# A change to a kernel

A Trainium2 kernel in raw Bass. Each change is traced through the code before it is run; then its result is given, and at the end why.

## The inputs

From the reference program:

~~~python
D_MODEL = 1024
BATCH = 1
SEQ = 512
DEPTH = 2
N_MIXERS = 2
HEAD_DIM = 64
A_Q_HEADS = 12
A_KV_HEADS = 4
A_GROUP = A_Q_HEADS // A_KV_HEADS
WINDOW = 128
BLOCK = 128
SPAN = BLOCK + 2 * WINDOW
B_HEADS = 12
GRID_W = 64
NB_ROWS_MAX = 8
NB_COLS = 16
MEM_HEADS = 4
MEM_LEN = 256
N_BUCKETS = 32
MAX_DISTANCE = 128
D_FF = -(-8 * D_MODEL // (3 * 256)) * 256
RMS_EPS = 1e-6
A_IN = (A_Q_HEADS + 2 * A_KV_HEADS + MEM_HEADS) * HEAD_DIM
B_IN = (3 * B_HEADS + MEM_HEADS) * HEAD_DIM
MIX_WIDTH = (A_Q_HEADS + MEM_HEADS) * HEAD_DIM
NEG = -1e30
DEPTH_2 = 1
DIL_GROUPS = ((128, 1), (512, 4), (2048, 16))
DIL_HEADS_PER_GROUP = 4
N_DIL_HEADS = DIL_HEADS_PER_GROUP * len(DIL_GROUPS)
N_SB_HEADS = 8
DIL_WIDTH = N_DIL_HEADS * HEAD_DIM
DIL_OUT_WIDTH = DIL_HEADS_PER_GROUP * HEAD_DIM
SB_WIDTH = N_SB_HEADS * HEAD_DIM
D_FF_2 = 4 * D_MODEL
NEG_INF = -1e30
IN_COLS = 3 * DIL_WIDTH + 3 * SB_WIDTH + 2 * D_MODEL
_drawn_inputs = setup_inputs
def setup_inputs(seed=0):
    out = dict(first_inputs(seed))
    for name, value in second_inputs(seed + 1).items():
        if name != "x":
            out[name + "_2"] = value
    return out
def setup_inputs(seed=0):
    import zlib
    import numpy as np
    out = dict(_drawn_inputs(seed))
    spreads = {}
    factors = {'sink_a': 8.0,
     'norm_mix_g_2': 8.0,
     'b_gate_2': 8.0,
     'norm_mlp_g_2': 5.097,
     'norm_final_g_2': 2.895}
    for name, (base, spread) in spreads.items():
        noise = np.random.default_rng([zlib.crc32(name.encode()), seed]).standard_normal(out[name].shape)
        drawn = base * np.exp(spread * noise) if base else spread * noise
        out[name] = __import__('jax').numpy.asarray(drawn.astype(out[name].dtype))
    for name, factor in factors.items():
        out[name] = (out[name] * factor).astype(out[name].dtype)
    return out
~~~

## The kernel

This version passes the check below. Parts that the changes do not touch are left out, as marked.

~~~python
import math
from contextlib import ExitStack
import numpy as np
import concourse.bass as bass
from concourse import mybir
P = 128
D = 1024
S = 512
DC = D // P
HD = 64
MEM = 256
FF = 2816
# ... lines 13 to 23 left out
    def __init__(self, tiles, width=S, stair=False):
        self.tiles, self.width, self.stair = tiles, width, stair
    def after(self, k):
        return self.tiles[k][-1][0] + 1
def program(nc, t, out):
# ... lines 29 to 66 left out
    with ExitStack() as ctx:
        at = [(nc.sbuf_base + 31) // 32 * 32]
# ... lines 69 to 85 left out
        K = 1024
# ... lines 87 to 89 left out
        q_buf = place("q_buf", [P, DC, S], F32, low)
# ... lines 91 to 98 left out
        pt_short = place("pt_short", [P, 4, S], F32, low + 28 * K)
# ... lines 100 to 123 left out
        sb_ql = place("sb_ql", [P, 2, S], F32R, at[0])
# ... lines 125 to 129 left out
        pts_short = [pt_short[:, i, :] for i in range(4)]
        sq_sum = place("sq_sum", [P, S])
        rstd = place("rstd", [P, S])
        rstd_mem = place("rstd_mem", [P, MEM])
        col = place("col", [P, 8])
        col_mem = place("col_mem", [P, 2])
        sb_qk = place("sb_qk", [P, 4, S], F32, at[0])
        mk = place("mk", [P, 2, 2, MEM])
# ... lines 138 to 143 left out
        zero_bias = place("zero_bias", [P, MEM])
# ... lines 145 to 148 left out
        sums = place("sums", [P, 4, 2, 4])
# ... lines 150 to 155 left out
        assert at[0] <= nc.sbuf_usable_end, at[0]
        ps = [ctx.enter_context(nc.psum_tensor(f"bank{i}", [P, 512], F32)) for i in range(8)]
# ... lines 158 to 175 left out
        s_ready, s_masked, p_exp = sem("s_ready"), sem("s_masked"), sem("p_exp")
        den_done, rden_done, p_ready = sem("den_done"), sem("rden_done"), sem("p_ready")
        t_ready, pt_copied, pv_done = sem("t_ready"), sem("pt_copied"), sem("pv_done")
        o_hi_done, o_ready = sem("o_hi_done"), sem("o_ready")
# ... lines 180 to 186 left out
        def reordered(layer, dst, src):
            if layer == 0:
                return dst.rearrange("p (q r) -> p r q", q=GRID), src.rearrange("p (r q) -> p r q", q=GRID)
            return dst.rearrange("p (r q) -> p q r", q=GRID), src.rearrange("p (q r) -> p q r", q=GRID)
# ... lines 191 to 194 left out
        def classed(dst, src):
            return dst.rearrange("p (r j) -> p j r", r=4), src.rearrange("p (j r) -> p j r", r=4)
        def unclassed(dst, src):
            return dst.rearrange("p (j r) -> p r j", r=4), src.rearrange("p (r j) -> p r j", r=4)
        def bank_in(phase, i):
            if phase == 2 and i == 7:
                return ps[6]
            return ps[(i + 4) % 8] if phase == 1 else ps[i]
# ... lines 203 to 210 left out
            return ps[new + k] if k < 4 else ps[old + k - 3] if k < 7 else ps[new + (k - 7) % 4]
        def bank_before(st, k):
            if not st.stair or k >= 11:
                return k - 4
            return k - 7
        class Step:
            def __init__(self, pair, pair_no, qtile, pieces, vs, biased, blocks=None, key_rows=None):
                self.pair, self.pair_no, self.qtile, self.pieces, self.vs = pair, pair_no, qtile, pieces, vs
# ... lines 219 to 231 stand in the diff
            steps = []
# ... lines 233 to 239 stand in the diff
                    steps.append(Step(6 + c, 6 + c, i, [both], vs, False))
            return steps
        def window_steps():
            steps = []
            for c in range(6):
# ... lines 245 to 261 stand in the diff
        def grid_steps():
            steps = []
            spans = [(0, 192, 256, ((0, P), (64, P)), (0, 1), (slice(0, 64), slice(0, P))),
                     (64, 256, 0, ((0, P), (P, P)), (1, 2), (slice(0, P), slice(0, P))),
                     (192, 256, 0, ((0, P), (P, P)), (2, 3), (slice(0, P), slice(0, P))),
                     (320, 192, 448, ((0, P), (64, P)), (3, 0), (slice(0, P), slice(64, P)))]
            for c in range(6):
# ... lines 269 to 275 stand in the diff
            return steps + mem_steps(1)
        def dilated_steps():
            steps = []
            for p in range(2):
                for i in range(4):
                    near, own = P * min(i + 1, 2), 32 * (i + 1)
                    width, b0 = near + 2 * own, (0, 192, 576, 1024)[i]
                    lo_t = max(0, i - 1)
                    blocks = [(first, P) for first in range(0, near, P)] + [(near, own), (near + own, own)]
                    both, vs = [], []
                    for half in range(2):
                        r_ = rows(half)
                        scores = [(slice(0, P), 0, near, q_buf[r_, p, P * i:P * i + P],
                                   k2_buf[r_, p, P * lo_t:P * lo_t + near])]
                        of = [v_buf[:, kt, P * p + 64 * half:P * p + 64 * half + 64] for kt in range(lo_t, i + 1)]
                        n = len(of)
                        for g in (1, 2):
                            c = 2 * g + p
                            for r in range(4):
                                cols = slice(32 * r, 32 * r + 32)
                                scores.append((cols, near + own * (g - 1), own,
                                               q_buf[r_, c, P * r + 32 * i:P * r + 32 * i + 32],
                                               k2_buf[r_, c, P * r:P * r + own]))
# ... lines 299 to 305 stand in the diff
        attention = [window_steps(), grid_steps(), dilated_steps()]
        pt_bufs = [pts_short, pts_short, pts_dil]
        S_LAG_T, S_LAG_V = 2, 3
        def prob_of(phase, s, half):
            return probs_short[2 * (s % 3) + half]
        def pt_of(phase, s, half):
            return pt_bufs[phase][2 * (s % 2) + half]
        STICK = {0: (0, 0, 0), 1: (1, 0, 512), 3: (1, 384, 896), 2: (2, 0, 1024)}
# ... lines 314 to 316 left out
        def _(sp):
# ... lines 318 to 322 left out
            def load_x(part):
                cs = slice(2 * part, 2 * part + 2)
# ... lines 325 to 348 left out
        def _(pool):
            nc.gpsimd.memset(ones[:, :], 1.0).then_inc(ones_set, 1)
            nc.gpsimd.memset(raw[:, 1, :P], -1.0).then_inc(consts_set, 1)
            nc.gpsimd.memset(zero_bias[:, :], 0.0).then_inc(consts_set, 1)
# ... lines 353 to 363 left out
            def sum_kept(n, kept, width):
                pool.wait_ge(sq_summed, n)
                for c in range(1, DC):
                    pool.wait_ge(sq_done, DC * n + c + 1)
                    first = kept[:, 0, :] if c == 1 else sq_sum[:, :width]
                    if c > 1:
                        pool.wait_ge(sq_pooled, stat_count(n) + c - 1)
                    nc.gpsimd.tensor_tensor(sq_sum[:, :width], first, kept[:, c, :], ALU.add).then_inc(sq_pooled, 1)
# ... lines 372 to 376 left out
            sum_kept(1, sq_mem, MEM)
            pool.wait_ge(table_out, 16)
            pool.wait_ge(consts_in, 64)
            masked = [0]
            loads = [0, 0, 0, 0]
            def biases(phase):
                before = masked[0]
                through = []
                for st in attention[phase]:
                    masked[0] += 2 * len(st.pieces)
                    if st.biased and st.last:
                        through.append(masked[0])
                ring = 1 if phase == 2 else 2
                for pair in range(len(through)):
                    if pair >= ring or before:
                        pool.wait_ge(s_masked, through[pair - ring] if pair >= ring else before)
                    for half in range(2):
                        h, slot = 2 * pair + half, 2 * (pair % ring) + half
# ... lines 395 to 406 left out
                    if phase == 1:
                        for half in range(2):
# ... lines 409 to 411 left out
                            for dst, src in ((slice(256, 448), slice(64, 256)), (slice(448, 640), slice(0, 192)),
                                             (slice(0, 256), slice(0, 256))):
                                if dst.start == 0:
                                    pool.wait_ge(bias_set, 24 + 3 * (2 * pair + half) + 2)
                                nc.gpsimd.tensor_tensor(bias_grid[:, slot, dst], table_of[:, src],
                                                        grid_masks[:, dst], ALU.add).then_inc(bias_set, 1)
# ... lines 418 to 432 left out
        def _(act):
# ... lines 434 to 450 left out
            def values(groups, read):
                for g, us in enumerate(groups):
# ... lines 453 to 463 left out
            def lead(c, src, dst, gain):
                nc.scalar.activation(dst, src, ACT.Copy, scale=gains[:, gain + c:gain + c + 1]).then_inc(h_hi_done, 1)
            def statistic(n, dst, acc, width=S):
# ... lines 467 to 471 left out
                nc.scalar.activation(dst[:, :width], acc[:, :width], ACT.Ln, bias=eps[:, 0:1],
                                     scale=1.0 / D).then_inc(ln_done, 1)
                act.wait_ge(ln_done, n + 1)
                nc.scalar.activation(dst[:, :width], dst[:, :width], ACT.Exp, scale=-0.5).then_inc(rstd_done, 1)
            def turn_x(layer, c):
                dst, src = reordered(layer, x_moved[:, c, :], xT[:, c, :])
                nc.scalar.copy(dst, src).then_inc(x_turned, 1)
            def read_f(n, f, at_, gain, turned_layer=None):
                def read(k, acc, done):
                    act.wait_ge(unit_done, done)
                    square_streamed(n, k, acc[:, :])
                    if k < 4:
                        nc.scalar.activation(f[:, at_ + k, :], acc[:, :], ACT.Copy,
                                             scale=gains[:, gain + k:gain + k + 1]).then_inc(acc_read_act, 1)
                    if turned_layer is not None and k < 4:
# ... lines 487 to 489 left out
            def leads(n, gain, split):
                for c in range(DC):
                    act.wait_ge(x_ready, n_x[0] - DC + c + 1)
                    lead(c, xT[:, c, :], h_hi[:, c, :], gain)
# ... lines 494 to 499 left out
            def columns(k_at, dst, n):
                def read(k, acc, done):
                    if k == k_at:
                        cols[0] += 1
                        act.wait_ge(col_ready, cols[0])
                        nc.scalar.activation(dst[:, :n], ps[4 * ((side[0] + 1) % 2)][:, :n], ACT.Copy).then_inc(col_read, 1)
                return read
            cols = [0]
            def logs_and_exps():
                act.preload_act_table_set("natural_log_exp_and_others")
# ... lines 510 to 515 stand in the diff
                    act.wait_ge(t_ready, turned[0] + 1)
                    nc.scalar.activation(buf[:, :w], bank_in(phase, 4 + turned[0] % 2)[:, :w],
                                         ACT.Copy).then_inc(pt_copied, 1)
                    turned[0] += 1
            def exps(phase, s, st):
                m = len(st.pieces)
                for half in range(2):
                    act.wait_ge(s_masked, masked[0] + 2 * m - 1 + half)
                    top = low_stat[:, s % 4, half, m - 1:m]
                    for k, both in enumerate(st.pieces):
                        p = both[half]
                        part = prob_of(phase, s, half)[:, p["at"]:p["at"] + p["width"]]
                        nc.scalar.activation(part, part, ACT.Exp, bias=top, scale=-1.0,
                                             accum_out=sums[:, s % 4, half, k:k + 1]).then_inc(p_exp, 1)
                masked[0] += 2 * m
            def copy_output(phase, d, steps, o_hi):
                if not steps[d].last:
                    return
                act.wait_ge(pv_done, pv[0] + d + 1)
                dst, src = o_hi[:, steps[d].pair, :], bank_in(phase, 6 + steps[d].pair_no % 2)[:, :]
                if phase == 2:
                    dst, src = unclassed(dst, src)
                nc.scalar.copy(dst, src).then_inc(o_hi_done, 1)
            def softmax(phase, o_hi, beside=None):
                steps = attention[phase]
                n = len(steps)
                for s in range(n + S_LAG_V):
                    if phase < 2:
# ... lines 544 to 547 left out
                        if 0 <= s - S_LAG_V < n:
                            copy_output(phase, s - S_LAG_V, steps, o_hi)
                    else:
# ... lines 551 to 554 left out
                        if 0 <= s - S_LAG_V < n:
                            copy_output(phase, s - S_LAG_V, steps, o_hi)
# ... lines 557 to 559 left out
            masked, turned, pv = [0], [0], [0]
            logs_and_exps()
            act.wait_ge(gains_in, 16)
            for c in range(DC):
                if c % 2 == 0:
                    act.wait_ge(x_in[c // 2], 16)
                lead(c, xT[:, c, :], h_hi[:, c, :], G_MIX_PRE)
# ... lines 567 to 578 left out
            for c in range(DC):
                lead(c, memT[:, c, :], mh_hi[:, c, :], G_MEM)
                nc.scalar.activation(sq_mem[:, c, :], memT[:, c, :], ACT.Square).then_inc(sq_done, 1)
            def mem_values(layer):
                def read(g, accs):
                    for kt in range(2):
                        nc.scalar.activation(mv[:, layer, kt, :], accs[kt][:, :256], ACT.Copy,
                                             scale=col_mem[:, kt:kt + 1]).then_inc(acc_read_act, 1)
                return read
            def read_values(g, accs, at_=0):
                for kt in range(4):
                    nc.scalar.activation(v_buf[:, kt, 256 * g:256 * g + 256], accs[kt][:, :256], ACT.Copy,
                                         scale=col[:, at_ + kt:at_ + kt + 1]).then_inc(acc_read_act, 1)
            def read_dilated_values(g, accs):
                read_values(g, accs, 4 if g else 0)
            def read_shifted_values(g, accs):
                for kt in range(4):
                    for half in range(2):
                        tile, to = (kt + half, 1 - half) if 0 < kt + half < 4 else (0, half)
                        nc.scalar.activation(v_buf[rows(to), tile, 256 * g:256 * g + 256], accs[kt][rows(half), :256],
                                             ACT.Copy, scale=col[rows(half), kt:kt + 1]).then_inc(acc_read_act, 1)
            def read_gate(k, acc, done):
                p, pair = k // 2 % 2, k // 2
# ... lines 602 to 604 left out
                else:
                    act.wait_ge(prod_done, n_prod[0] + pair + 1)
                    nc.scalar.copy(a_hi[:, pair, :], raw[:, p, :]).then_inc(a_hi_done, 1)
            for layer in range(2):
                if layer == 0:
                    turned_read = columns(9, col, 4)
                    def read_first(k, acc, done):
                        if k == 8:
                            statistic(1, rstd_mem, ps[4], MEM)
# ... lines 614 to 616 left out
                        if k == 9:
                            cols[0] += 1
                            nc.scalar.activation(col_mem[:, :], ps[4][:, 8:10], ACT.Copy).then_inc(col_read, 1)
# ... lines 620 to 666 left out
            def read_value_tiles(g, us):
                for kt in range(4):
# ... lines 669 to 672 left out
                    nc.scalar.activation(v_buf[:, kt, 256 * g:256 * g + 256], ps[4 * g + kt][:, :256], ACT.Copy,
                                         scale=col[:, kt:kt + 1]).then_inc(acc_read_act, 1)
# ... lines 675 to 688 left out
            for s in range(N_SB + 2):
                if s + 1 < N_SB:
                    round_qk(s + 1)
                if s < N_SB:
# ... lines 693 to 699 left out
                    nc.scalar.activation(L, L, ACT.Exp, scale=-1.0).then_inc(e_done, 1)
                    act.wait_ge(e_done, s + 1)
                    for c, w in STICK_BANKS:
                        nc.scalar.activation(L[:, c:c + w], L[:, c:c + w], ACT.Ln, bias=1.0).then_inc(l_done, 1)
                    hi_to(gates_sb.after(s) + 2)
                if s % 2 and s >= 3:
                    pair = (s - 3) // 2
                    act.wait_ge(pv_done, pv[0] + pair + 1)
                    nc.scalar.copy(o2_hi[:, 2 + pair, :], ps[6][:, :]).then_inc(o_hi_done, 1)
# ... lines 709 to 717 left out
            def sigmoid(gate, of, q):
                nc.scalar.activation(gate, gate, ACT.Sigmoid,
                                     bias=gains[:, G_BIAS + 8 * of + q:G_BIAS + 8 * of + q + 1]).then_inc(act_done, 1)
# ... lines 721 to 733 left out
            def read_x(k, acc, done):
                act.wait_ge(x_ready, n_x[0] + k + 1)
                lead(k, xT[:, k, :], h_hi[:, k, :], G_MLP2)
# ... lines 737 to 758 left out
        def _(dve):
            ahead, side = [0], [0]
            n_h, n_prod, n_a, n_dve, n_silu, n_td, n_x = [0], [0], [0], [0], [0], [0], [0]
            def lo_to(u):
                while ahead[0] <= min(u, N_UNITS - 1):
                    v = ahead[0]
                    dve.wait_ge(w_hi_done, v + 1)
                    nc.vector.tensor_tensor(slot(w_lo, v), slot(w_raw, v), slot(w_hi, v).bitcast(F32),
                                            ALU.subtract).then_inc(w_split, 1)
# ... lines 768 to 781 left out
            def trail(c, src, dst_hi, dst_lo, gain):
                dve.wait_ge(h_hi_done, n_h[0] + c + 1)
                nc.vector.scalar_tensor_tensor(dst_lo, src, gains[:, gain + c:gain + c + 1], dst_hi.bitcast(F32),
                                               ALU.mult, ALU.subtract).then_inc(h_ready, 1)
            def add_normed(n, f, at_, f_side, post, pre, turned_layer=None):
# ... lines 787 to 790 left out
                def scale(c):
# ... lines 792 to 798 left out
                def add(c):
                    dve.wait_ge(t_done, n_td[0] + c + 1)
                    x_old = xT[:, c, :]
                    if turned_layer is not None:
# ... lines 803 to 806 left out
                scale(0)
                add(0)
                for c in range(DC):
                    if c + 1 < DC:
                        scale(c + 1)
# ... lines 812 to 816 left out
            def read_qk(q_tiles, dst):
                def read(k, acc, done):
                    dve.wait_ge(unit_done, done)
                    scale = HD ** -0.5 if k in q_tiles else 1.0
                    nc.vector.scalar_tensor_tensor(dst(k), acc[:, :], scale, rstd[:, :], ALU.mult,
                                                   ALU.mult).then_inc(acc_read_dve, 1)
                return read
# ... lines 824 to 834 stand in the diff
                                    if phase == 1:
                                        dve.wait_ge(bias_set, 24 + 3 * (2 * st.pair_no + half + 1))
                                    else:
                                        slot, loads = bias_load(phase, st.pair_no, half)
                                        dve.wait_ge(bias_in[slot], 16 * loads)
                                        if phase == 0:
                                            dve.wait_ge(bias_set, 2 * (2 * st.pair_no + half + 1))
                                dve.wait_ge(s_ready, masked[0] + 1)
                                if k:
                                    dve.wait_ge(s_masked, masked[0] - 1)
# ... lines 845 to 854 stand in the diff
                        expd[0] += 2 * m
                        dve.wait_ge(p_exp, expd[0])
                        total = sums[:, i, :, 0]
                        if m > 1:
                            nc.vector.tensor_reduce(den[:, i, :], sums[:, i, :, :m], axis=AX.X, op=ALU.add).then_inc(den_done, 1)
                            dens[0] += 1
                            dve.wait_ge(den_done, dens[0])
                            total = den[:, i, :]
                        nc.vector.reciprocal(rden[:, i, :], total).then_inc(rden_done, 1)
                        rdens[0] += 1
                        dve.wait_ge(rden_done, rdens[0])
# ... lines 866 to 887 stand in the diff
            for c in range(DC):
                trail(c, xT[:, c, :], h_hi[:, c, :], h_lo[:, c, :], G_MIX_PRE)
                if c < 3:
                    lo_to(c)
            n_h[0] += DC
            lo_to(7)
            dve.wait_ge(table_mm, 1)
# ... lines 895 to 897 left out
            for dst, src in ((neg_tri, raw[:, 0, :P]), (unseen, raw[:, 0, P:2 * P]), (neg_ones, raw[:, 1, :P])):
                nc.vector.tensor_copy(dst[:, :], src).then_inc(masks_rounded, 1)
# ... lines 900 to 902 left out
            def read_proj_a(k, acc, done):
                if k == 0:
                    dve.wait_ge(rstd_done, 1)
                if 6 <= k < 8:
                    dve.wait_ge(unit_done, done)
                    for kv in range(2):
                        for half in range(2):
                            nc.vector.tensor_tensor(k_buf[rows(half), 2 * (k - 6) + kv, :], acc[rows(kv), :],
                                                    rstd[rows(kv), :], ALU.mult).then_inc(acc_read_dve, 1)
                else:
                    read_qk(range(10), lambda k: q_buf[:, k if k < 6 else k - 2, :])(k, acc, done)
            def read_proj_b(k, acc, done):
                if k == 0:
                    dve.wait_ge(rstd_done, 6)
                read_qk((0, 1, 2, 3, 4, 5, 12, 13),
                        lambda k: k_buf[:, k - 6, :] if 6 <= k < 12 else q_buf[:, k if k < 6 else k - 6, :])(k, acc, done)
            def read_mem_k(layer):
                def read(k, acc, done):
                    dve.wait_ge(unit_done, done)
                    dve.wait_ge(rstd_done, 2)
                    nc.vector.tensor_tensor(mk[:, layer, k, :], acc[:, :MEM], rstd_mem[:, :],
                                            ALU.mult).then_inc(acc_read_dve, 1)
                return read
            def read_gate_up(k, acc, done):
                p, pair = k // 2 % 2, k // 2
                dve.wait_ge(unit_done, done)
                dst, of = reordered(layer, (act_out, raw)[k % 2][:, p, :], acc[:, :])
                nc.vector.tensor_tensor(dst, of, reordered(layer, raw[:, p, :], rstd[:, :])[1],
                                        ALU.mult).then_inc(acc_read_dve, 1)
                if k % 2:
                    dve.wait_ge(acc_read_dve, n_dve[0] + k + 1)
                    dve.wait_ge(act_done, n_silu[0] + pair + 1)
                    nc.vector.tensor_tensor(raw[:, p, :], raw[:, p, :], act_out[:, p, :], ALU.mult).then_inc(prod_done, 1)
                    dve.wait_ge(a_hi_done, n_a[0] + pair + 1)
                    nc.vector.tensor_tensor(a_lo[:, pair, :], raw[:, p, :], a_hi[:, pair, :].bitcast(F32),
                                            ALU.subtract).then_inc(a_ready, 1)
# ... lines 939 to 970 left out
            def read_dilated(k, acc, done):
                dve.wait_ge(unit_done, done)
                dst, src, root = q_buf[:, k, :] if k < 6 else k2_buf[:, k - 6, :], acc[:, :], rstd[:, :]
                scale = HD ** -0.5 if k < 6 else 1.0
                def write(of, part, roots):
                    nc.vector.scalar_tensor_tensor(of, part, scale, roots, ALU.mult, ALU.mult).then_inc(acc_read_dve, 1)
                if k < 2:
                    for i in range(4):
                        tile = slice(P * i, P * i + P)
                        root_i = classed(dst[:, tile], root[:, tile])[1]
                        write(*classed(dst[:, tile], src[:, tile]), root_i)
                elif k in (6, 7):
                    write(dst, src, root)
# ... lines 984 to 995 left out
            def remainders(h):
                c, own, other = h // 2, rows(h % 2), rows(1 - h % 2)
                dve.wait_ge(sb_hi, 3 * h + 1)
                nc.vector.tensor_tensor(sb_ks[other, h % 2, :], sb_k[c][own, :], sb_ks[own, h % 2, :].bitcast(F32),
                                        ALU.subtract).then_inc(sb_lo, 1)
                dve.wait_ge(sb_hi, 3 * h + 2)
                nc.vector.tensor_tensor(sb_ql[own, h % 2, :], sb_q[c][own, :], sb_qs[own, h % 2, :].bitcast(F32),
                                        ALU.subtract).then_inc(sb_lo, 1)
# ... lines 1004 to 1006 left out
            for s in range(N_SB + 2):
                if s + 1 < N_SB:
                    remainders(s + 1)
                if s < N_SB:
# ... lines 1011 to 1020 left out
                    nc.vector.tensor_tensor(L_lo[:, :], L, L_hi[:, :].bitcast(F32), ALU.subtract).then_inc(l_ready, 1)
                if s % 2 and s >= 3:
                    pair = (s - 3) // 2
                    o_count[0] += 1
                    dve.wait_ge(o_hi_done, o_count[0])
                    nc.vector.tensor_tensor(o2_lo[:, 2 + pair, :], ps[6][:, :], o2_hi[:, 2 + pair, :].bitcast(F32),
                                            ALU.subtract).then_inc(o_ready, 1)
# ... lines 1028 to 1032 left out
            def read_gates(k, acc, done):
# ... lines 1034 to 1041 left out
                if j == 2:
# ... lines 1043 to 1045 left out
                    nc.vector.tensor_tensor(a_lo[:, q, :], raw[:, 0, :], a_hi[:, q, :].bitcast(F32),
                                            ALU.subtract).then_inc(a_ready, 1)
# ... lines 1048 to 1058 left out
            def read_squared(k, acc, done):
# ... lines 1060 to 1065 left out
                nc.vector.tensor_tensor(a_lo[:, k, :], raw[:, k % 2, :], a_hi[:, k, :].bitcast(F32),
                                        ALU.subtract).then_inc(a_ready, 1)
# ... lines 1068 to 1080 left out
        def _(pe):
# ... lines 1082 to 1085 left out
            mm = nc.tensor.matmul
# ... lines 1087 to 1115 left out
            def dense(st, rhs, reads, wait_rhs=lambda chunk: None, hooks={}):
                begin_side()
                seen = 0
                for k, i, c in chunk_order(st):
# ... lines 1120 to 1133 left out
                    mm(acc, w1, hi, start=start, stop=False)
                    mm(acc, w1, lo, start=False, stop=False)
                    last = mm(acc, w2, hi, start=False, stop=end)
                    if c == m - 1:
                        last.then_inc(unit_done, 1)
                    if (k, chunk) in hooks:
                        hooks[k, chunk]()
            def tile_part(st, k, rhs, chunks, counted):
# ... lines 1142 to 1146 left out
                for c in chunks:
                    hi, lo = rhs(c)
                    cols = slice(P * c, P * c + P)
                    w1, w2 = w_hi[:, u % 4, cols], w_lo[:, u % 4, cols]
                    mm(ps[7][:, :], w1, hi, start=c == 0, stop=False)
                    mm(ps[7][:, :], w1, lo, start=False, stop=False)
                    last = mm(ps[7][:, :], w2, hi, start=False, stop=c == DC - 1)
                if chunks[-1] == DC - 1:
                    last.then_inc(unit_done, 1)
            def reads_of(sem_, base, counts=None):
                return lambda k: (sem_, base + (k + 1 if counts is None else sum(counts[:k + 1])))
            def value_tile(us, base, hi, lo, kt):
                keys = slice(P * kt, P * kt + P)
                for half, u in enumerate(us):
                    if kt == 0:
                        pe.wait_ge(w_split, u + 1)
                    for c in range(4):
                        cols = slice(256 * c, 256 * c + 256)
                        w1, w2 = w_hi[:, u % 4, cols], w_lo[:, u % 4, cols]
                        a1, a2 = hi[:, 4 * half + c, keys], lo[:, 4 * half + c, keys]
                        acc = ps[base + kt][:, :256]
                        mm(acc, a1, w1, start=half == 0 and c == 0, stop=False)
                        mm(acc, a1, w2, start=False, stop=False)
                        last = mm(acc, a2, w1, start=False, stop=half == 1 and c == 3)
                    if kt == 3:
                        last.then_inc(unit_done, 1)
                    elif half:
                        last.then_inc(v_ready, 1)
            def values(groups, hi, lo, tiles, reads=1):
                for g, us in enumerate(groups):
                    begin_side()
                    for half, u in enumerate(us):
                        pe.wait_ge(w_split, u + 1)
                        for c in range(4):
                            cols = slice(256 * c, 256 * c + 256)
                            w1, w2 = w_hi[:, u % 4, cols], w_lo[:, u % 4, cols]
                            for kt in range(tiles):
                                keys = slice(P * kt, P * kt + P)
                                a1, a2 = hi[:, 4 * half + c, keys], lo[:, 4 * half + c, keys]
                                acc = ps[4 * (side[0] % 2) + kt][:, :256]
                                mm(acc, a1, w1, start=half == 0 and c == 0, stop=False)
                                mm(acc, a1, w2, start=False, stop=False)
                                last = mm(acc, a2, w1, start=False, stop=half == 1 and c == 3)
                        last.then_inc(unit_done, 1)
                    end_side(act=reads * tiles)
            def add_seven(n, acc):
                def add():
# ... lines 1194 to 1196 left out
                    mm(acc[:, :], ones[:, :], sq_sum[:, :], start=True, stop=False)
                return add
            def add_last(n, acc):
                pe.wait_ge(sq_done, DC * (n + 1))
                mm(acc[:, :], ones[:, :], sq[:, 1, :], start=False, stop=True).then_inc(sq_summed, 1)
                n_norm[0] += 1
            def add_all(n, acc, width=S):
                def add():
# ... lines 1205 to 1207 left out
                    mm(acc[:, :width], ones[:, :], sq_sum[:, :width], start=True, stop=True).then_inc(sq_summed, 1)
                    n_norm[0] += 1
                return add
            def turn_rms(n, src, tiles, acc, first=0, classes=False):
                def turn():
                    pe.wait_ge(rstd_done, n + 1)
                    for r in range(4 if classes else 0):
                        mm(acc[:, 4 + r:5 + r], by_class(src[:, :])[:, r, :], ident[:, 0:1], start=True, stop=True)
                    for kt in range(tiles):
                        last = mm(acc[:, first + kt:first + kt + 1], src[:, P * kt:P * kt + P], ident[:, 0:1],
                                  start=True, stop=True)
                    last.then_inc(col_ready, 1)
                    n_col[0] += 1
                return turn
            def wait_h(c):
                pe.wait_ge(h_ready, n_h[0] - DC + c + 1)
            def wait_a(n):
                def wait(c):
                    if c >= n - 2:
                        pe.wait_ge(a_ready, n_a[0] - n + c + 1)
                return wait
            def softmax(phase, beside=None, rhs=None, after=None):
# ... lines 1230 to 1235 stand in the diff
                            for half in range(2):
                                if scored[0] + half >= 4:
                                    pe.wait_ge(s_masked, scored[0] + half - 3)
                            n_s = len(both[0]["scores"])
                            for x in range(n_s):
                                for half, p in enumerate(both):
# ... lines 1242 to 1253 stand in the diff
                            wait_reads((n_act[0], 0, 0))
                        tile_part(beside, s, rhs, range(4), n_dve[0])
                    if after and s == n + 2:
                        value_tile(after, 0, h_hi, h_lo, 3)
# ... lines 1258 to 1264 stand in the diff
                            pe.wait_ge(o_ready, heads[0] + st.pair_no - banks + 1)
                        n_v = len(st.vs[0])
                        for x in range(n_v):
                            for half in range(2):
                                v, keys, block, of = st.vs[half][x]
                                out_ = bank_in(phase, 6 + st.pair_no % 2)[rows(half), :]
                                turned_p = pt_of(phase, d, half)[keys, P * block:P * block + P]
                                if phase < 2:
# ... lines 1273 to 1279 left out
                                last = mm(out_, v, turned_p, start=x == 0, stop=x == n_v - 1,
                                          skip_group_check=phase == 2)
                        last.then_inc(pv_done, 1)
                    if beside and s < len(beside.tiles):
                        tile_part(beside, s, rhs, range(4, DC), n_dve[0])
                    if after and s in (n, n + 1):
                        pe.wait_ge(s_masked, scored[0])
                        for kt in ((0, 1), (2,))[s - n]:
                            value_tile(after, 0, h_hi, h_lo, kt)
                    d = s - S_LAG_T
                    if d == 0:
                        wait_reads((n_act[0], 0, 0))
                    if 0 <= d < n:
                        for half in range(2):
                            ready[0] += 1
# ... lines 1295 to 1307 stand in the diff
                pe.wait_ge(table_in, 48)
                mm(ps[4][:N_HEADS, :], table[:, :], one_hot[:, :], start=True, stop=True).then_inc(table_mm, 1)
            def add_first():
                pe.wait_ge(ones_set, 1)
                pe.wait_ge(table_set, 1)
                add_all(0, ps[4])()
            def h(c):
# ... lines 1315 to 1319 left out
            for layer in range(2):
# ... lines 1321 to 1330 left out
                if layer == 0:
                    hooks = {(3, 0): turn_table, (5, 2): add_first, (8, 3): add_all(1, ps[old], MEM), (9, 3): turn_both}
# ... lines 1333 to 1335 left out
                end_side(dve=sum(counts), lent=sum(counts[:7]))
# ... lines 1337 to 1348 left out
                for inner in range(2):
                    n = 2 + 4 * layer + 2 * inner
                    new, old = 4 * (side[0] % 2), 4 * ((side[0] + 1) % 2)
                    last = (DC - 1, (4, 14)[inner])
                    if inner == 0:
                        def wait_o(c):
                            if c >= DC - 2:
                                pe.wait_ge(o_ready, heads[0] - DC + c + 1)
                        dense(w_out[layer], h, reads_of(acc_read_act, n_act[0]), wait_o,
                              {last: add_seven(n, ps[old + 3])})
                    else:
                        dense(down[layer], a, reads_of(acc_read_act, n_act[0]), wait_a(FC),
                              {last: add_seven(n, ps[old + 3])})
# ... lines 1362 to 1382 left out
            for kt in range(4):
                if kt == 0:
                    pe.wait_ge(pt_copied, copied[0])
                if kt == 2:
                    pe.wait_ge(o_ready, heads[0])
# ... lines 1388 to 1392 left out
            def stick_values(pair):
                pe.wait_ge(a_exp, 6 * pair + 6)
                if pair:
                    pe.wait_ge(o_ready, heads[0] + pair)
                for kt in range(4):
                    src = STICK[kt][2]
                    for half in range(2):
                        A, e = (prob[:, 2, :], pt1[:, :])[half], 2 * pair + half
                        last = mm(ps[6][rows(half), P * kt:], v_buf[:, kt, 64 * e:64 * e + 64],
                                  A[:, src:src + S - P * kt], start=kt == 0, stop=kt == 3, skip_group_check=True)
                last.then_inc(pv_done, 1)
            pe.wait_ge(masks_rounded, 4)
            for s in range(N_SB + 1):
                if s < N_SB:
# ... lines 1407 to 1412 left out
                    for b, kts in enumerate(((0,), (1, 3), (2,))):
                        for kt in kts:
                            _, col, _ = STICK[kt]
                            keys, acc = slice(P * kt, P * kt + P), z[b][:, col:col + S - P * kt]
# ... lines 1417 to 1424 left out
                        last = mm(of, ident_r[:, :], seen, start=False, stop=False, skip_group_check=True)
                        last.then_inc(z_ready, 1)
# ... lines 1427 to 1432 left out
                if 0 <= e < N_SB:
                    z = [ps[3 * (e % 2) + b] for b in range(3)]
                    pe.wait_ge(l_ready, e + 1)
                    for b, kts in enumerate(((0,), (1, 3), (2,))):
                        for kt in kts:
                            _, col, at_ = STICK[kt]
                            for part in (L_hi, L_lo):
                                last = mm(z[b][:, col:col + S - P * kt], neg_tri[:, :], part[:, at_:at_ + S - P * kt],
                                          start=False, stop=kt == 3, skip_group_check=True)
                            for later in range(kt + 1, 4):
# ... lines 1443 to 1445 left out
                                for part in (L_hi, L_lo):
                                    last = mm(z[b][:, first:first + w], neg_ones[:, :], part[:, src:src + w],
                                              start=False, stop=later == 3 and part is L_lo, skip_group_check=True)
                        last.then_inc(c_ready, 1)
# ... lines 1450 to 1457 left out
            dense(gates, h, reads_of(acc_read_dve, n_dve[0]),
                  hooks={(0, DC - 1): last_pair, (1, 1): lambda: pe.wait_ge(o_ready, heads[0])})
# ... lines 1460 to 1469 left out
            for hf in range(2):
# ... lines 1471 to 1474 left out
                last = side[0]
# ... lines 1476 to 1489 left out
def _constants():
# ... lines 1491 to 1493 left out
    for q0, k0, keys in ((16, 8, 32), (0, 0, 24), (48, 40, 24)):
# ... lines 1495 to 1498 left out
    row = np.arange(P)[:, None]
    token, step = 4 * (row % 32) + row // 32, row % 32
    alibi = np.empty((4, P, 1536), np.float32)
    for head in range(4):
        at = 0
# ... lines 1504 to 1591 left out
~~~

## The check

Each version is built for the chip and then run in the instruction-level simulator with its race detector on. The run must end, and the outputs must be finite and agree with the reference within bounds. A version can fail by a data race, a semaphore race, a deadlock, NaN or inf, wrong values, a read of memory that it has not written, or a refusal by the build. The simulator fills memory that was never written with NaN and refuses most reads of bytes that still belong to an earlier tile.

## Change 1, to the kernel above

~~~diff
--- before.py
+++ after.py
@@ -219,13 +219,15 @@
                 self.biased = biased
                 self.first, self.last = qtile == 0, qtile == 3
                 self.width = sum(both[0]["width"] for both in pieces)
+                self.copies = 2
                 self.blocks = blocks or [(first, P) for first in range(0, pieces[0][0]["keys"], P)]
                 key_rows = key_rows or [slice(0, P)] * len(vs[0])
                 self.vs = [[v if type(v) is tuple else (v, key_rows[x], x, slice(0, P)) for x, v in enumerate(of)]
                            for of in vs]
                 for p in pieces[0]:
                     if "scores" not in p:
-                        p["scores"] = [(slice(0, P), p["first_key"], p["keys"], p["q"], p["k"])]
+                        self.copies = 1 if len(self.blocks) == 2 else 2
+                        p["scores"] = [(slice(0, P), p["col"] + p["first_key"], p["keys"], p["q"], p["k"])]
         def rows(half):
             return slice(64 * half, 64 * half + 64)
         def mem_steps(layer):
@@ -233,7 +235,7 @@
             for c in range(2):
                 for i in range(4):
                     both = [dict(q=q_buf[rows(half), 6 + c, P * i:P * i + P], k=mk[rows(half), layer, c, :],
-                                 bias=zero_bias[:, :], width=MEM, keys=MEM, first_key=0, sink=None, at=0)
+                                 bias=zero_bias[:, :], width=MEM, keys=MEM, first_key=0, col=0, at=0)
                             for half in range(2)]
                     vs = [[mv[:, layer, kt, P * c + 64 * half:P * c + 64 * half + 64] for kt in range(2)]
                           for half in range(2)]
@@ -245,17 +247,14 @@
                 for i in range(4):
                     lo_t, hi_t = max(0, i - 1), min(3, i + 1)
                     keys = P * (hi_t - lo_t + 1)
-                    if hi_t == i + 1:
-                        b0, first_key, sink = 1 + P * (lo_t - i + 1), 0, keys
-                    else:
-                        b0, first_key, sink = 0, 1, 0
+                    b0, first_key = (1 + P, 0) if i == 0 else (0, 1)
                     both, vs = [], []
                     for half in range(2):
                         kv, slot = (2 * c + half) // 3, 2 * (c % 2) + half
                         both.append(dict(q=q_buf[rows(half), c, P * i:P * i + P],
                                          k=k_buf[rows(half), kv, P * lo_t:P * lo_t + keys],
                                          bias=bias_window[:, slot, b0:b0 + keys + 1], width=keys + 1, keys=keys,
-                                         first_key=first_key, sink=sink, at=0))
+                                         first_key=first_key, col=b0, at=0))
                         vs.append([v_buf[:, kt, 64 * kv:64 * kv + 64] for kt in range(lo_t, hi_t + 1)])
                     steps.append(Step(c, c, i, [both], vs, True))
             return steps + mem_steps(0)
@@ -269,7 +268,7 @@
                 for i, (k0, keys, b0, blocks, tiles, key_rows) in enumerate(spans):
                     both = [dict(q=q_buf[rows(half), c, P * i:P * i + P], k=k_buf[rows(half), c, k0:k0 + keys],
                                  bias=bias_grid[:, 2 * (c % 2) + half, b0:b0 + keys], width=keys, keys=keys,
-                                 first_key=0, sink=None, at=0) for half in range(2)]
+                                 first_key=0, col=0, at=0) for half in range(2)]
                     vs = [[v_buf[part, kt, P * c + 64 * half:P * c + 64 * half + 64]
                            for kt, part in zip(tiles, key_rows)] for half in range(2)]
                     steps.append(Step(c, c, i, [both], vs, True, blocks, key_rows))
@@ -299,7 +298,7 @@
                                 of.append((v_buf[0:own, r, P * c + 64 * half:P * c + 64 * half + 64],
                                            slice(0, own), n + g - 1, cols))
                         both.append(dict(scores=scores, bias=bias_dil[half][:, b0:b0 + width], width=width,
-                                         keys=width, first_key=0, sink=None, at=0))
+                                         keys=width, first_key=0, col=0, at=0))
                         vs.append(of)
                     steps.append(Step(p, p, i, [both], vs, True, blocks))
             return steps
@@ -510,6 +509,13 @@
             def copy_turned(phase, d, steps):
                 if d >= 2:
                     act.wait_ge(pv_done, pv[0] + d - 1)
+                if steps[d].copies == 1:
+                    both = pt_short[:, 2 * (d % 2):2 * (d % 2) + 2, :2 * P]
+                    act.wait_ge(t_ready, turned[0] + 1)
+                    nc.scalar.activation(both, bank_in(phase, 4 + turned[0] % 2)[:, :].rearrange("p (h q) -> p h q", h=2),
+                                         ACT.Copy).then_inc(pt_copied, 1)
+                    turned[0] += 1
+                    return
                 for half in range(2):
                     buf = pt_of(phase, d, half)
                     w = P * len(steps[d].blocks)
@@ -824,11 +830,23 @@
             def softmax(phase, o_hi, o_lo, beside=None, read=None):
                 steps = attention[phase]
                 n = len(steps)
+                def output_remainder(d):
+                    if not (0 <= d < n and steps[d].last):
+                        return
+                    st = steps[d]
+                    o_count[0] += 1
+                    dve.wait_ge(o_hi_done, o_count[0])
+                    dst, src = o_lo[:, st.pair, :], bank_in(phase, 6 + st.pair_no % 2)[:, :]
+                    lead = o_hi[:, st.pair, :].bitcast(F32)
+                    if phase == 2:
+                        lead = unclassed(lead, src)[0]
+                        dst, src = unclassed(dst, src)
+                    nc.vector.tensor_tensor(dst, src, lead, ALU.subtract).then_inc(o_ready, 1)
                 for s in range(n + S_LAG_V):
                     if s < n:
                         st = steps[s]
                         if s >= 3:
-                            dve.wait_ge(t_ready, turned[0] + sum(2 * len(x.pieces) for x in steps[:s - 2]))
+                            dve.wait_ge(t_ready, turned[0] + sum(x.copies for x in steps[:s - 2]))
                         for k, both in enumerate(st.pieces):
                             for half, p in enumerate(both):
                                 if k == 0 and st.first and st.biased:
@@ -845,10 +863,12 @@
                                 start = low_stat[:, s % 4, half, k - 1:k] if k else BIG
                                 nc.vector.tensor_tensor_reduce(
                                     out=prob_of(phase, s, half)[:, p["at"]:p["at"] + p["width"]],
-                                    in0=bank_in(phase, masked[0] % 4)[:, :p["width"]], in1=p["bias"], scale=-1.0,
+                                    in0=bank_in(phase, masked[0] % 4)[:, p["col"]:p["col"] + p["width"]], in1=p["bias"], scale=-1.0,
                                     scalar=start, op0=ALU.add, op1=ALU.min,
                                     accum_out=low_stat[:, s % 4, half, k:k + 1]).then_inc(s_masked, 1)
                                 masked[0] += 1
+                    if phase < 2:
+                        output_remainder(s - S_LAG_V - 1)
                     d = s - 1
                     if 0 <= d < n:
                         m, i = len(steps[d].pieces), d % 4
@@ -866,22 +886,15 @@
                         for half in range(2):
                             part = prob_of(phase, d, half)[:, :steps[d].width]
                             nc.vector.tensor_scalar(part, part, rden[:, i, half:half + 1], None, ALU.mult).then_inc(p_ready, 1)
-                    d = s - S_LAG_V
-                    if 0 <= d < n and steps[d].last:
-                        st = steps[d]
-                        o_count[0] += 1
-                        dve.wait_ge(o_hi_done, o_count[0])
-                        dst, src = o_lo[:, st.pair, :], bank_in(phase, 6 + st.pair_no % 2)[:, :]
-                        lead = o_hi[:, st.pair, :].bitcast(F32)
-                        if phase == 2:
-                            lead = unclassed(lead, src)[0]
-                            dst, src = unclassed(dst, src)
-                        nc.vector.tensor_tensor(dst, src, lead, ALU.subtract).then_inc(o_ready, 1)
+                    if phase == 2:
+                        output_remainder(s - S_LAG_V)
                     if beside and s < len(beside.tiles) + 1:
                         lo_to(beside.tiles[0][0][0] + s + 3)
                     if beside and s < len(beside.tiles):
                         read(s, ps[7], beside.after(s))
-                turned[0] += sum(2 * len(x.pieces) for x in steps)
+                if phase < 2:
+                    output_remainder(n - 1)
+                turned[0] += sum(x.copies for x in steps)
             masked, expd, dens, rdens, o_count, turned = [0], [0], [0], [0], [0], [0]
             def bias_load(phase, pair, half):
                 return (2 * (pair % 2) + half, pair // 2 + 1) if phase == 0 else (half, 6 + pair + 1)
@@ -1230,6 +1243,10 @@
                 wait_reads((freed[-2][0], n_dve[0], n_x[0]))
                 steps = attention[phase]
                 n = len(steps)
+                for bank in range(4 if phase == 0 else 0):
+                    for c in (0, 385):
+                        mm(bank_in(0, bank)[:, c:c + 1], q_buf[rows(bank % 2), 0, :P], zero_bias[rows(bank % 2), 0:1], start=True,
+                           stop=True)
                 for s in range(n + S_LAG_V):
                     if s < n:
                         for both in steps[s].pieces:
@@ -1242,12 +1259,8 @@
                                     of, first, w, q, k = p["scores"][x]
                                     last = mm(bank_in(phase, (scored[0] + half) % 4)[of, first:first + w], q, k,
                                               start=True, stop=True)
-                                    if x == n_s - 1 and p["sink"] is None:
+                                    if x == n_s - 1:
                                         last.then_inc(s_ready, 1)
-                            for half, p in enumerate(both):
-                                if p["sink"] is not None:
-                                    mm(bank_in(phase, (scored[0] + half) % 4)[:, p["sink"]:p["sink"] + 1], p["q"],
-                                       zero_bias[rows(half), 0:1], start=True, stop=True).then_inc(s_ready, 1)
                             scored[0] += 2
                     if beside and s < len(beside.tiles):
                         if s == 0:
@@ -1258,7 +1271,7 @@
                     d = s - S_LAG_V
                     if 0 <= d < n:
                         st = steps[d]
-                        copied[0] += 2 * len(st.pieces)
+                        copied[0] += st.copies
                         pe.wait_ge(pt_copied, copied[0])
                         banks = 1 if phase == 2 else 2
                         if st.first and st.pair_no >= banks:
@@ -1295,13 +1308,15 @@
                             pe.wait_ge(p_ready, ready[0])
                             if turned[0] >= 2:
                                 pe.wait_ge(pt_copied, turned[0] - 1)
+                            one, base = steps[d].copies == 1, 2 * P * half if steps[d].copies == 1 else 0
                             at_ = steps[d].pieces[0][half]["first_key"]
                             for kt, (first, w) in enumerate(steps[d].blocks):
-                                last = nc.tensor.transpose(bank_in(phase, 4 + turned[0] % 2)[:w, P * kt:P * kt + P],
+                                last = nc.tensor.transpose(bank_in(phase, 4 + turned[0] % 2)[:w, base + P * kt:base + P * kt + P],
                                                            prob_of(phase, d, half)[:, at_ + first:at_ + first + w],
                                                            ident[:, :])
-                            last.then_inc(t_ready, 1)
-                            turned[0] += 1
+                            if half or not one:
+                                last.then_inc(t_ready, 1)
+                                turned[0] += 1
                 heads[0] += steps[-1].pair_no + 1
             scored, ready, turned, copied, heads = [0], [0], [0], [0], [0]
             def turn_table():
~~~

### Trace

1. Hunks in order.
 - `Step`: new `copies`; scores start at `col + first_key`.
 - `mem_steps`, grid, dilated: `sink=None` becomes `col=0`.
 - `window_steps`: `b0, first_key` become (129, 0) for i=0 and (0, 1) otherwise, with `col=b0`.
 - ACT `copy_turned`: one 512-column copy into two `pt_short` slots when `copies == 1`; touches banks 4/5 of the phase, `t_ready`, `pt_copied`.
 - DVE `softmax`: `output_remainder` moved for phases 0 and 1, `in0` shifted by `col`, `t_ready` counts by `copies`.
 - PE `softmax`: eight one-column zero matmuls in phase 0; sink matmuls removed, `s_ready` on the score matmul; `copied` by `copies`; paired transposes share a bank.

2. Window columns. i=0: keys 256, scores in bank columns 129..384, DVE reads `[129:386]` with bias 129..385, so the sink is bank column 385, prob column 256. The old form had the same b0=129 and sink 256. i=1 and 2: keys 384, scores in 1..384, reads 0..384, bias 0..384, sink column 0. i=3: scores 1..256, reads 0..256. Is bias column 0 a sink entry with block i-1 at 1..128? The old i=3 used `b0, first_key, sink = 0, 1, 0` with lo_t=i-1, so yes. Transposes start at `at_ = first_key`, 1 for i=1, so prob columns 1..384 are the keys. Width is 385, as before. Bounds: column 385 lies within 512.

3. Who writes bank columns 0 and 385? `for bank in range(4 if phase == 0 else 0)` with `for c in (0, 385)` writes all 128 partitions with q times `zero_bias`, which is 0 for finite q. Do window scores overwrite either? The ranges 129..384, 1..384 and 1..256 exclude both. Transposes use banks 4/5 and outputs 6/7. Memory steps write columns 0..255, but they are appended after all 24 window steps and have no sink. `value_tile(after, 0, ...)` runs only from s=n. The zeros last as long as they are needed.
 A later `start=True` clears the bank's written bits, not its data; the Trainium skill's PSUM page says bytes that the matmul does not write stay readable by VectorE. No non-start matmul follows on them here.

4. Are banks 0..3 free, and the operands written, at these eight matmuls? They follow `wait_reads((freed[-2][0], n_dve[0], n_x[0]))`. In the old code steps 0 and 1 wrote banks 0,1 and 2,3, with `if scored[0] + half >= 4` giving no wait and d=0's `wait_reads` coming only at s=2. Is there a wait between steps 0 and 1 that bank 2 needed? Only the `beside` one, and `tile_part` writes `ps[7]`, which is phase 0's output bank for odd pairs; phase 2 remaps output 7 to `ps[6]`, so `beside` belongs there. All four banks are therefore covered by the first wait. q chunk 0 is read by step 0 for both halves, after the same DVE count. `zero_bias` was read by step 0's sink matmuls after that same prefix. The body of `wait_reads` is left out.

5. Row tiles. Init on bank b uses `rows(bank % 2)`; scores of a half go to `(scored[0] + half) % 4` with scored even, so parity equals half. Would two row tiles write one bank at once? No, a bank gets the same 64 rows from both. Both operands start on the same partition, and the one-column output matches the removed sink form. Matmuls finish in program order per the skill's TensorE page, so an `s_ready` increment on the score also covers the earlier zeros.

6. `s_ready`. Each half increments once, at x == n_s-1. Phase 0: bank 0 then bank 1, values 1 and 2. DVE waits `masked[0] + 1`. After value 1, PE may still write bank 1 while DVE reads bank 0; different banks. Nothing else writes bank 0 before its `s_masked` wait. Dilated steps have 9 score matmuls per half, the last one counted, as before.

7. `copies`. Window: 1,2,2,1 for block counts 2,3,3,2. Memory: keys 256, two blocks, 1. Grid: every `blocks` tuple has two entries of width P, 1. Dilated has `scores` already, so 2. Totals: phase 0 is 6*6+8=44, phase 1 is 24+8=32, phase 2 is 16. ACT, PE and DVE all count with these.

8. Paired transposes. Step 0: half 0 in columns 0..255, half 1 in 256..511 of bank 4, both with turned=0; `t_ready` goes to 1 after half 1. ACT waits `turned[0] + 1` = 1 and views the bank as `p (h q)`, h=2, q=256, matching `base = 2 * P * half`. All 128 partitions are written since w=P in every one-copy step. Destination slots `2 * (d % 2)` and +1 agree with `pt_of`. Each operand's dim 0 is the partition, legal for ScalarE reading PSUM.
 Step 1 (two copies): turned=1 in bank 5; turned=2 in bank 4 waits `pt_copied` >= 1, exactly step 0's copy. Step 2: turned=3 waits 2, turned=4 waits 3. Step 3: turned=5 waits 4, for both halves. Step 4: turned=6, bank 4, waits 5, and the user of turned=4 was copy number 5. Correct. At phase 1, turned=44 waits 43; the last pv of phase 0 has already waited 44.

9. Could these waits cycle? The newest copy a transposition of step d needs belongs to step d-1 at most, as in the old form. The copy for d-1 needs its own `t_ready` and `pv_done` of d-3, both earlier on PE. The call order in ACT `softmax` lines 544 to 547 is left out. No new dependency is added.

10. Reuse of probs and pt. DVE at s writes probs slot s%3 after `t_ready` for `steps[:s-2]`, steps 0..s-3. At s=3 that is 1 (step 0, both halves); at s=4 it is 3. Last, s=31: steps 0..28, total 44-3=41, since the last three are memory steps. ACT reuses pt slots after `pv[0] + d - 1`, i.e. step d-2. PE waits `copied` 1, 3, 5, 6 for steps 0..3 before values. Exact.

11. `output_remainder`. For phases 0/1 it runs for s-4 after masking s, through n-2 at s=n+2, then `output_remainder(n - 1)` after the loop. Every last step is handled once, in order, so `o_count` matches. PE's first step of pair p needs `o_ready` for pair p-2, whose last step 4p-5 is handled at DVE s=4p-1; PE asks at s=4p+3.
 Could DVE's wait block PE at s=4p-1? `o_hi_done` for step s-4 needs PE's values at its iteration s-1, whose scores need masks of step s-3 and whose probabilities were signalled at DVE iteration s-3. All precede it.
 Did anything lean on the old order? The final `s_masked` no longer implies the next-to-last output's remainder, but `p_ready` of step n-2 still follows it. The final remainder is guarded in `wait_o` by `o_ready`; the dense bank order at lines 1120 to 1133 is left out. That remainder used to follow the last `p_ready` too. Phase 2 keeps s-3 in its old place.

12. DVE operands: `in0` in PSUM at byte 516 for i=0, 4-byte aligned; `in1` in SBUF, so there is one PSUM tensor input. Legal.

13. Weighing. No fault was found. The riskiest new access is DVE's read of bank columns 385 and 0, written only once; it is closed by the eight initial matmuls and by score ranges 129..384 and 1..384, which never touch them, with memory steps last. Second is the shared transpose bank, closed by `if half or not one:` and the 44/32/16 copy counts. The remaining risk lies in left-out lines. The forecast is a pass.

Verdict before the run: it passes the check (chance of passing: 90 in 100).

### Result

The version passed the check. It also gave the right result on a Trainium2 chip.

## Why change 1 passed

A near version failed with a data race:

~~~text
PsumBankConflict: PSUM bank conflict (core 0): PE WRITE(bank1) and the earlier PE WRITE(bank1) both use PSUM bank 1, partitions 0-31, and nothing orders them: the earlier instruction is PE instruction #541 and engine PE is only synchronized with PE instructions through #489. PSUM collision: two Tensor Engine matmuls from different row tiles (stationary operands at SBUF partitions 0 and 64, tiling mode 64x128) write the same PSUM bank quadrant (partitions 0-127 and 0-127) without ordering. The PE array runs different row tiles of one tiling mode concurrently; on trn2 this is NRT error 1004 (PSUM_COLLISION) at 4 or more fp32 columns per matmul and silently wrong sums at 1-2 columns.
[cut]
~~~

From that version to this one:

~~~diff
--- before.py
+++ after.py
@@ -1246,5 +1246,5 @@
                 for bank in range(4 if phase == 0 else 0):
                     for c in (0, 385):
-                        mm(bank_in(0, bank)[:, c:c + 1], q_buf[rows(0), 0, :P], zero_bias[rows(0), 0:1], start=True,
+                        mm(bank_in(0, bank)[:, c:c + 1], q_buf[rows(bank % 2), 0, :P], zero_bias[rows(bank % 2), 0:1], start=True,
                            stop=True)
                 for s in range(n + S_LAG_V):
~~~

The change drops the per-step sink matmuls and zeroes columns 0 and 385 of banks 0 to 3 once, ahead of the scores. Data is safe: window scores cover 129..384, 1..384 or 1..256, and the memory steps come last. The delicate point is which PE row tile writes the zeros.

Scores of `half` go to bank `(scored[0] + half) % 4`. `scored[0]` is even, so banks 1 and 3 are always written from `rows(1)`, partitions 64 to 127. The first two steps have no `s_masked` wait, since `if scored[0] + half >= 4` is false, so nothing separates the zeros from the first score in a bank. `rows(bank % 2)` gives both writes the same row tile.

The near version used `rows(0)` for every bank. Bank 1 then received zeros from the tile at partition 0 and scores from the tile at partition 64. The message reports those start partitions, PE against PE on bank 1. The exact pair is likely a zero matmul and the first half-1 score. Bank 3 has the same mismatch in the code, but no run shows it.

The deciding rule is in the message and in the Trainium skill's PSUM page: different row tiles of one tiling mode must not write one bank and quadrant unordered. Queue order alone does not separate them.

The trace in hindsight. The forecast was right. Step 5 decided it: it matched bank parity to `half` and concluded "a bank gets the same 64 rows from both", the property the near version lost. Step 3 closed the data risk, and steps 7, 8 and 10 the shared transpose copy. The recounted totals 44, 32 and 16, the waits 1, 3, 5, 6 and the value 41 all agree with the code.



Step 4 rests on the left-out body of `wait_reads`, step 9 on the left-out ACT call order, and step 11 on the left-out dense bank order. The pass settles those doubts for the simulator, and the right result on the chip agrees. Step 13 ranked the stale columns as riskiest; the near run shows the row tile was at least as delicate.

To carry over. When a small matmul is added or moved to prefill a PSUM bank, check that it uses the same operand row partitions as the next matmul of its tiling mode into that bank and quadrant, or that a wait or an explicit drain separates the two; program order on PE does not order different row tiles of one tiling mode.
